# A change to a kernel

A Trainium2 kernel in Tile. Each change is traced through the code before it is run; then its result is given, and at the end why.

## The inputs

From the reference program:

~~~python
D_MODEL = 1024
BATCH = 1
SEQ = 256
DEPTH = 2
N_MIXERS = 2
N_MAMBA = (DEPTH + 1) // 2
N_MOBA = DEPTH // 2
SSM_EXPAND = 2
SSM_D_INNER = SSM_EXPAND * D_MODEL
SSM_HEAD_DIM = 64
SSM_HEADS = SSM_D_INNER // SSM_HEAD_DIM
SSM_GROUPS = 8
SSM_HEADS_PER_GROUP = SSM_HEADS // SSM_GROUPS
SSM_STATE = 128
SSM_CONV = 4
SSM_CHUNK = 256
SSM_CONV_DIM = SSM_D_INNER + 2 * SSM_GROUPS * SSM_STATE
SSM_IN_DIM = SSM_D_INNER + SSM_CONV_DIM + SSM_HEADS
ATTN_HEAD_DIM = 64
ATTN_HEADS = D_MODEL // ATTN_HEAD_DIM
MOBA_BLOCK = 256
MOBA_TOPK = 3
MOBA_Q_CHUNK = 16
ALIBI_MAX_BIAS = 8.0
D_FF = 2816
RMS_EPS = 1e-6
N_CONV_LAYERS = (DEPTH + N_MIXERS - 1) // N_MIXERS
N_NSA_LAYERS = DEPTH // N_MIXERS
CONV_WIDTH = 31
N_HEADS = 16
HEAD_DIM = 64
N_KV = 4
GROUP = N_HEADS // N_KV
ROT_DIM = HEAD_DIM // 4
ROPE_THETA = 500000.0
CMP_LEN = 32
CMP_STRIDE = 16
CMP_HIDDEN = 256
SEL_LEN = 64
SEL_TOPK = 16
WINDOW = 512
Q_BLOCK = 128
FFN_CONV_WIDTH = 3
EPS = 1e-6
PROJ_COLS = sum(PROJ_SIZES)
def setup_inputs(seed=0):
    out = dict(first_inputs(seed))
    for name, value in second_inputs(seed + 1).items():
        if name != "x":
            out[name + "_2"] = value
    return out
def setup_inputs(seed=0):
    import zlib
    import numpy as np
    out = dict(_drawn_inputs(seed))
    spreads = {}
    factors = {'ssm_conv_b': 6.036,
     'ssm_d': 4.882,
     'ssm_norm_w': 2.967,
     'conv_b_pw1_2': 3.838,
     'conv_ln_b_2': 4.021,
     'nsa_q_norm_2': 8.0,
     'nsa_kc_norm_2': 8.0,
     'nsa_ks_norm_2': 8.0,
     'nsa_kw_norm_2': 8.0,
     'nsa_pe_k_2': 8.0,
     'ffn_b_dw_2': 4.318}
    for name, (base, spread) in spreads.items():
        noise = np.random.default_rng([zlib.crc32(name.encode()), seed]).standard_normal(out[name].shape)
        drawn = base * np.exp(spread * noise) if base else spread * noise
        out[name] = __import__('jax').numpy.asarray(drawn.astype(out[name].dtype))
    for name, factor in factors.items():
        out[name] = (out[name] * factor).astype(out[name].dtype)
    return out
~~~

## The kernel

This version passes the check below. Parts that the changes do not touch are left out, as marked.

~~~python
import math
from contextlib import ExitStack
import numpy as np
import concourse.bass as bass
import concourse.tile as tile
from concourse import mybir
F32 = mybir.dt.float32
F32R = mybir.dt.float32r
BF16 = mybir.dt.bfloat16
I32 = mybir.dt.int32
AF = mybir.ActivationFunctionType
ALU = mybir.AluOpType
AX = mybir.AxisListType
PSUM = bass.MemoryType.PSUM
P = 128
T = 256
NT = T // P
D = 1024
KT = D // P
DFF = 2816
NPAIR = DFF // 256
PIECE = 1024
CHUNK = 2 * PIECE
RAW_BUFS = 3
HL_BUFS = 6
EPS = 1e-6
class Weights:
    def __init__(self, K, plan):
# ... lines 29 to 38 stand in the diff
        self.ready = {}
# ... lines 40 to 83 stand in the diff
            self._one()
        r = self.ready.pop(self.nw_get)
# ... lines 86 to 94 stand in the diff
                    fn()
                else:
                    nxt.append((c - 1, fn))
            self.deferred = nxt
    def defer(self, c, fn):
        self.deferred.append((c, fn))
class Kern:
    def __init__(self, tc, ins, ctx):
        self.tc, self.nc, self.ins = tc, tc.nc, ins
        nc = self.nc
        e = ctx.enter_context
        self.const = e(tc.tile_pool(name="const", bufs=1))
        self.raw_p = e(tc.tile_pool(name="raw_p", bufs=RAW_BUFS))
        self.hl_p = e(tc.tile_pool(name="hl_p", bufs=HL_BUFS))
        self.big = e(tc.tile_pool(name="big", bufs=1))
        self.work = e(tc.tile_pool(name="work", bufs=2))
        self.small = e(tc.tile_pool(name="small", bufs=2))
        self.ps_d = e(tc.tile_pool(name="ps_d", bufs=1, space=PSUM))
        self.ps_g = e(tc.tile_pool(name="ps_g", bufs=1, space=PSUM))
        self.ps_t = e(tc.tile_pool(name="ps_t", bufs=2, space=PSUM))
# ... lines 115 to 122 left out
        self.rows = self.mod_ctx.enter_context(tc.tile_pool(name="rows", bufs=2))
# ... lines 124 to 131 left out
        return self.ps_t.tile([P, 512], F32, name="tr", tag="tr")
# ... lines 133 to 139 left out
    def rsqrt(self, w, n=1, mul=1.0):
# ... lines 141 to 149 left out
        for it, ww in enumerate((w, w4[:], w16[:])):
# ... lines 151 to 160 left out
            y2 = self.small.tile([np_, n], F32, name=f"rs_y{it}", tag=f"rs_y{it}_{n}", bufs=(4 if it == 2 else 2))
# ... lines 162 to 173 left out
    def bcast_row(self, name, pool=None, n=D, tag=None):
        t = (pool or self.rows).tile([P, n], F32, name=tag or name, tag=tag or name)
        src = self.ins[name]
        self.nc.gpsimd.dma_start(out=t[:], in_=src.partition_broadcast(P))
        return t
    def mod_start(self, m):
        self.mods[m] = {"acc": {}}
    def mod_piece(self, m, sec, kt, raw):
        nc = self.nc
        st = self.mods.setdefault(m, {})
        if kt == 0:
            acc = self.rows.tile([P, D], F32, name="macc", tag="macc", bufs=1)
            nc.gpsimd.memset(acc[:], 0.0)
            nc.gpsimd.dma_start(out=acc[0:1, :], in_=self.ins["mod_b"][m:m + 1, sec * D:(sec + 1) * D])
            st["acc"] = acc
        acc = st["acc"]
        nc.vector.scalar_tensor_tensor(acc[:], raw, self.c_act[:, kt:kt + 1], acc[:], op0=ALU.mult, op1=ALU.add)
        if kt == KT - 1:
# ... lines 192 to 197 stand in the diff
                ps = self.pst()
                nc.tensor.matmul(ps[:], self.ones_r[:], hi[:], start=True, stop=False)
                nc.tensor.matmul(ps[:], self.ones_r[:], lo[:], start=False, stop=True)
                if sec == 0:
                    nc.vector.scalar_tensor_tensor(row[:, s], ps[:], 1.0, row[:, s], op0=ALU.add, op1=ALU.mult)
                else:
                    nc.scalar.activation(row[:, s], ps[:], AF.Copy,
                                         scale=(0.5 if sec == 2 and m % 3 != 1 else 1.0))
            for hf in range(2):
                s = slice(hf * 512, (hf + 1) * 512)
                hi = self.rows.tile([P, 512], F32R, name="mhi", tag="mhi")
                lo = self.rows.tile([P, 512], F32R, name="mlo", tag="mlo")
                nc.scalar.activation(hi[:], acc[:, s], AF.Copy)
                nc.vector.tensor_tensor(lo[:], acc[:, s], hi[:].bitcast(F32), op=ALU.subtract)
                if m == self.m0 and sec < 2:
                    fin(hf, hi, lo)
                else:
                    self.W.defer(2 + hf, lambda hf=hf, hi=hi, lo=lo: fin(hf, hi, lo))
    def norm_rows(self, t, a_row, s_row, rstd=None):
        nc = self.nc
        xa = self.x[:, t, :]
        if rstd is None:
            rstd = self.row_stats(xa)
        if rstd is False:
            rstd = 1.0
        hs = []
        for hf in range(2):
# ... lines 225 to 227 left out
            if s_row is not None:
                nc.vector.tensor_tensor(h[:], h[:], s_row[:, s], op=ALU.add)
            hs.append(h)
# ... lines 231 to 248 left out
    def resid(self, t, hf, ps, gate_row, scale=None):
        nc = self.nc
        s = slice(hf * 512, (hf + 1) * 512)
        xs = self.x[:, t, s]
        if gate_row is None:
            if scale is None:
                nc.vector.tensor_tensor(xs, ps, xs, op=ALU.add)
            else:
                nc.vector.scalar_tensor_tensor(xs, ps, scale, xs, op0=ALU.mult, op1=ALU.add)
            return
        tmp = self.work.tile([P, 512], F32, name="rtmp", tag="rtmp", bufs=1)
        if scale is None:
            nc.vector.tensor_tensor(tmp[:], ps, gate_row[:, s], op=ALU.mult)
        else:
            nc.vector.scalar_tensor_tensor(tmp[:], ps, scale, gate_row[:, s], op0=ALU.mult, op1=ALU.mult)
        nc.vector.tensor_tensor(xs, tmp[:], xs, op=ALU.add)
    def ffn(self, m, prep, post):
        nc, W = self.nc, self.W
        gate = lambda: self.mods[m]["m_g"]
# ... lines 268 to 273 stand in the diff
            nc.scalar.activation(sg[:], gu[:, 0:256], AF.Silu)
            h = wk.tile([P, 256], F32, name="hid", tag="hid", bufs=3)
            nc.vector.tensor_tensor(h[:], sg[:], gu[:, 256:512], op=ALU.mult)
            return h
        def trans(hs, jp):
            ps = self.pst()
            hi = wk.tile([P, 2, T], F32R, name="hidhi", tag="hidhi")
            lo = wk.tile([P, 2, T], F32R, name="hidlo", tag="hidlo")
            for t in range(NT):
                for q in range(2):
                    self.transpose(ps[:, q * T + t * P: q * T + (t + 1) * P], hs[t][:, q * P:(q + 1) * P])
            f = lambda a: a.rearrange("p a b -> p (a b)")
            nc.scalar.activation(f(hi[:]), ps[:], AF.Copy)
            nc.vector.tensor_tensor(f(lo[:]), ps[:], f(hi[:]).bitcast(F32), op=ALU.subtract)
            hid[jp] = (hi, lo)
        def down(acc, jp, q, piece, ts):
            hi, lo = hid[jp]
            for t in ts:
                for hf in range(2):
# ... lines 293 to 295 left out
                    last = jp == NPAIR - 1 and q == 1
                    self.mm3(acc[t * 2 + hf][:], (hi[:, q, k], lo[:, q, k]), (piece[0][:, s], piece[1][:, s]),
                             first, last)
# ... lines 299 to 304 left out
        for jp in range(NPAIR):
# ... lines 306 to 308 left out
            if skew:
                ps = []
                for t in range(NT):
                    if jp == 0:
                        prep(t)
                    for i in range(4):
                        if t == 0:
                            ps.append(W.get())
# ... lines 317 to 320 left out
            else:
                for i in range(4):
                    pc = W.get()
# ... lines 324 to 331 left out
            elif jp < NPAIR - 1:
                for q in range(2):
                    pc = W.get()
                    down(acc, jp - 1, q, pc, range(NT))
                    W.done()
                trans(hs, jp)
            else:
                pcs = [W.get() for _ in range(2)]
                for q in range(2):
                    down(acc, jp - 1, q, pcs[q], [0])
                trans(hs, jp)
                pcs += [W.get() for _ in range(2)]
                for q in range(2):
                    down(acc, jp, q, pcs[2 + q], [0])
                for hf in range(2):
                    self.resid(0, hf, acc[hf][:], gate())
                post(0)
                for q in range(2):
                    down(acc, jp - 1, q, pcs[q], [1])
                    W.done()
                for q in range(2):
                    down(acc, jp, q, pcs[2 + q], [1])
                    W.done()
# ... lines 355 to 360 stand in the diff
        ctx = ExitStack()
        e = ctx.enter_context
        sb = e(tc_pool(self, "ssm_sb", 1))
        pa = ExitStack()
        wa = pa.enter_context(tc_pool(self, "ssm_a", 2))
        dr = e(self.tc.tile_pool(name="ssm_dr", bufs=1, space=bass.MemoryType.DRAM))
        G, R, HD = 8, 4, 64
        vec = nc.vector
        def small_in(nm, shape, src, bcast=False):
            t = sb.tile(shape, F32, name=nm)
            nc.gpsimd.dma_start(out=t[:], in_=src)
            return t
        cw = small_in("cw", [P, 32, 4], ins["ssm_conv_w"])
        cb = small_in("cb", [P, 32], ins["ssm_conv_b"])
        nw = small_in("nw", [P, 16], ins["ssm_norm_w"])
        vecs = sb.tile([P, 3, 32], F32, name="ssm_vecs")
        nc.gpsimd.dma_start(out=vecs[:].rearrange("p a b -> p (a b)"), in_=ins["ssm_vecs"].broadcast_to([P, 96]))
        tri = small_in("tri3", [P, 3 * P], ins["tri3"])
        x_tok = sb.tile([P, NT, 2048], F32, name="x_tok")
        cbm = sb.tile([P, G, 3 * P], F32, name="cbm")
        dt = sb.tile([P, NT, 32], F32, name="dt")
        acum = sb.tile([P, NT, 32], F32, name="acum")
        acumT = sb.tile([32, T], F32, name="acumT")
        ssq = sb.tile([P, NT, G], F32, name="ssq")
        scr = dr.tile([32, T], F32, name="scr")
        pc = W.get()
# ... lines 387 to 394 left out
        tl = lambda nm: sb.tile([P, NT, 32], F32, name=nm)
# ... lines 396 to 447 left out
        for g in range(G):
            for j in range(4):
                pc = W.get()
# ... lines 451 to 458 left out
                nc.scalar.activation(a[:], ps[:, 0:T], AF.Identity, scale=cw[:, ch, 3:4], bias=cb[:, ch:ch + 1])
# ... lines 460 to 503 left out
        def z_proj(i):
            g2 = [self.psg(0), self.psg(1)]
            for p4 in range(4):
                pc = W.get()
# ... lines 508 to 543 left out
        def y_trans(g):
# ... lines 545 to 549 left out
            for q in range(2):
                hi = wk.tile([P, T], F32R, name="yhi", tag="yhi", bufs=4)
                lo = wk.tile([P, T], F32R, name="ylo", tag="ylo", bufs=4)
# ... lines 553 to 555 left out
                vec.scalar_tensor_tensor(lo[:], src, sc, hi[:].bitcast(F32), op0=ALU.mult, op1=ALU.subtract)
                yT[2 * g + q] = (hi, lo)
        acc = None
        def wout(k, pc, ts):
            hi, lo = yT[k]
            for t in ts:
                for hf in range(2):
                    s = slice(hf * 512, (hf + 1) * 512)
                    tt = slice(t * P, (t + 1) * P)
                    self.mm3(acc[t * 2 + hf][:], (hi[:, tt], lo[:, tt]), (pc[0][:, s], pc[1][:, s]), k == 0, k == 15)
        x_trans(G - 1)
        pa.close()
        wk = e(tc_pool(self, "ssm_b", 2))
        prep_g(0)
        prep_g(1)
        for i in range(4):
# ... lines 572 to 576 left out
            if i < 3:
                prep_g(2 * i + 2)
                prep_g(2 * i + 3)
            if i > 0:
                for k in range(4 * i - 4, 4 * i):
                    wout(k, W.get(), range(NT))
                    W.done()
            y_trans(2 * i)
            y_trans(2 * i + 1)
        w2 = self.small.tile([P, NT], F32, name="yss", tag="yss")
        vec.tensor_reduce(w2[:], ssq[:], axis=AX.X, op=ALU.add)
        vec.tensor_scalar(w2[:], w2[:], float(2048 * EPS), None, op0=ALU.add)
        rstd = self.rsqrt(w2[:], NT, math.sqrt(2048.0))
        pcs = [W.get() for _ in range(4)]
        for t in range(NT):
            for q in range(4):
                wout(12 + q, pcs[q], [t])
                if t == NT - 1:
                    W.done()
# ... lines 596 to 601 stand in the diff
        for qt, sl in enumerate((slice(0, P), slice(P, 3 * P))):
            nc.vector.tensor_tensor_reduce(p[:, sl], bias[:, sl], ps[:, sl], 1.0, 3.0e38, ALU.add, ALU.min,
                                           mn[:, qt:qt + 1])
            nc.scalar.activation(p[:, sl], p[:, sl], AF.Exp, scale=-1.0, bias=mn[:, qt:qt + 1],
                                 accum_out=sm[:, qt:qt + 1])
    def p_trans(self, wk, p, on_act):
        nc = self.nc
        ps = self.pst()
        for b in range(3):
            self.transpose(ps[:, b * P:(b + 1) * P], p[:, b * P:(b + 1) * P])
        pt = wk.tile([P, 3 * P], F32, name="PT", tag="PT", bufs=4)
        if on_act:
            nc.scalar.activation(pt[:], ps[:, 0:3 * P], AF.Copy)
        else:
            nc.vector.tensor_copy(pt[:], ps[:, 0:3 * P])
        return pt
    def pv(self, pt, v0, v1, o0, o1):
        mm = self.nc.tensor.matmul
# ... lines 620 to 622 left out
    def rows_T(self, wk, o, name):
        nc = self.nc
        ps = self.pst()
        for t in range(NT):
            self.transpose(ps[:, t * P:(t + 1) * P], o[:, t, :])
        hi = wk.tile([P, T], F32R, name=name + "h", tag=name + "h", bufs=8)
        lo = wk.tile([P, T], F32R, name=name + "l", tag=name + "l", bufs=8)
        nc.scalar.activation(hi[:], ps[:, 0:T], AF.Copy)
        nc.vector.tensor_tensor(lo[:], ps[:, 0:T], hi[:].bitcast(F32), op=ALU.subtract)
        return hi, lo
    def out_mm(self, acc, kt, last, pc, pair, ts):
        for t in ts:
            tt = slice(t * P, (t + 1) * P)
            for hf in range(2):
                s = slice(hf * 512, (hf + 1) * 512)
                self.mm3(acc[t * 2 + hf][:], (pair[0][:, tt], pair[1][:, tt]), (pc[0][:, s], pc[1][:, s]),
                         kt == 0, kt == last)
    def moba(self, m, go, post):
        nc, W, ins = self.nc, self.W, self.ins
        vec = nc.vector
# ... lines 643 to 648 stand in the diff
        v_tok = sb.tile([P, NT, D], F32, name="v_tok")
        qT, kT, pr, oT, otok = {}, {}, {}, {}, {}
        for t in range(NT):
            go(t)
        def v_proj(i):
            g2 = [self.psg(0), self.psg(1)]
            for p4 in range(4):
                pc = W.get()
                for t in range(NT):
                    for kk in range(2):
                        k = p4 * 2 + kk
                        s = slice(kk * 512, (kk + 1) * 512)
                        self.mm3(g2[t][:], self.hTs(k, t), (pc[0][:, s], pc[1][:, s]), k == 0, k == KT - 1)
                W.done()
            for t in range(NT):
                nc.scalar.activation(v_tok[:, t, i * 512:(i + 1) * 512], g2[t][:], AF.Copy)
        def qk_proj(p):
            for j in range(2):
                pc = W.get()
# ... lines 668 to 679 left out
        def scores(p):
# ... lines 681 to 683 left out
            for e in range(2):
# ... lines 685 to 694 left out
                pr[p].append(pp)
# ... lines 696 to 725 left out
        pcs = []
        for kt in range(4):
            pc = W.get()
            if kt == 0:
                acc = [self.psd(b) for b in range(4)]
            self.out_mm(acc, kt, 7, pc, oT[kt], range(NT))
            W.done()
            if kt == 0:
                attend2(7, *st)
                o_trans(6)
            if kt == 1:
                o_trans(7)
        pcs = [W.get() for _ in range(4)]
        for t in range(NT):
            for q in range(4):
                self.out_mm(acc, 4 + q, 7, pcs[q], oT[4 + q], [t])
                if t == NT - 1:
                    W.done()
# ... lines 744 to 749 stand in the diff
        vec, act = nc.vector, nc.scalar
# ... lines 751 to 756 stand in the diff
        cols = sb.tile([P, 5, KT], F32, name="conf_cols")
        nc.gpsimd.dma_start(out=cols[:], in_=ins["conf_cols"])
        ba, bg, bd, lg, lb = (cols[:, i, :] for i in range(5))
        wd = sb.tile([P, KT, NTAP], F32, name="conf_wd")
        nc.gpsimd.dma_start(out=wd[:], in_=ins["conf_wd"])
        b2 = sb.tile([P, D], F32, name="conf_b2")
        nc.gpsimd.dma_start(out=b2[:], in_=ins["conf_b2"].broadcast_to([P, D]))
        wdh = sb.tile([P, KT, NPE], F32R, name="conf_wdh")
        wdl = sb.tile([P, KT, NPE], F32R, name="conf_wdl")
        vec.tensor_copy(wdh[:], wd[:, :, 0:NPE])
        vec.tensor_tensor(wdl[:], wd[:, :, 0:NPE], wdh[:].bitcast(F32), op=ALU.subtract)
        u_tok = sb.tile([P, NT, D], F32, name="u_tok")
        stats = sb.tile([P, NT, 2, 6], F32, name="bnst")
        for t in range(NT):
            go(t)
        for t in range(NT):
            nc.gpsimd.tensor_tensor(self.x[:, t, :], self.x[:, t, :], b2[:], op=ALU.add)
        st = {}
        def proj(c):
            ps = [self.psd((c % 2) * 2 + j) for j in range(2)]
            for j in (1, 0):
                pc = W.get()
# ... lines 779 to 785 left out
                else:
# ... lines 787 to 791 left out
                    lo = wk.tile([P, PAD + T], F32R, name="ulo", tag="ulo")
                    act.activation(hi[:], u[:], AF.Copy)
                    vec.tensor_tensor(lo[:], u[:], hi[:].bitcast(F32), op=ALU.subtract)
                    st[c] = (u, hi, lo)
# ... lines 796 to 805 left out
        def conv(c):
            u, hi, lo = st.pop(c)
            dh, dl = diag.pop(c)
            ps = self.psg(c % 2)
            for i in range(NPE):
                s = slice(i, i + T)
                self.mm3(ps[:, 0:T], (dh[:, i, :], dl[:, i, :]), (hi[:, s], lo[:, s]), i == 0, i == NPE - 1)
# ... lines 813 to 846 left out
            r = self.rsqrt(w[:])
            for hf in range(2):
                s = u_tok[:, t, hf * 512:(hf + 1) * 512]
                vec.tensor_scalar(s, s, mv[:, 0:1], r, op0=ALU.subtract, op1=ALU.mult)
        for c2 in range(KT // 2):
            ps = self.pst()
            for q in range(2):
                for t in range(NT):
                    c = c2 * 2 + q
                    self.transpose(ps[:, q * T + t * P:q * T + (t + 1) * P], u_tok[:, t, c * P:(c + 1) * P])
            for q in range(2):
                c = c2 * 2 + q
                s32 = wk.tile([P, T], F32, name="s32", tag="sig")
                act.activation(s32[:], ps[:, q * T:(q + 1) * T], AF.Silu, scale=lg[:, c:c + 1], bias=lb[:, c:c + 1])
                hi = sb.tile([P, T], F32R, name=f"shi{c}")
                lo = sb.tile([P, T], F32R, name=f"slo{c}")
                vec.tensor_copy(hi[:], s32[:])
                vec.tensor_tensor(lo[:], s32[:], hi[:].bitcast(F32), op=ALU.subtract)
# ... lines 865 to 870 stand in the diff
        for k in early:
            pc = W.get()
            self.out_mm(acc, k, nk - 1, pc, pairs[k], range(NT))
            W.done()
            if hook:
                hook(k)
        k0 = nk - 4
        pcs = [W.get() for _ in range(4)]
        for t in range(NT):
            for q in range(4):
                self.out_mm(acc, k0 + q, nk - 1, pcs[q], pairs[k0 + q], [t])
                if t == NT - 1:
                    W.done()
            for hf in range(2):
                self.resid(t, hf, acc[t * 2 + hf][:], gate_row)
            post(t)
    def cffn(self, li, prep, post):
        nc, W, ins = self.nc, self.W, self.ins
# ... lines 889 to 894 stand in the diff
        hid = {}
        def evac(gu, t):
            av = wk.tile([P, 512], F32, name="av", tag="av", bufs=3)
            act.activation(av[:], gu[:], AF.Copy, scale=prep.rstd[t])
            return av
        def trans(avs, o):
            ps = self.pst()
            for t in range(NT):
                for q in range(2):
                    self.transpose(ps[:, q * T + t * P:q * T + (t + 1) * P],
                                   avs[t][:, o + q * P:o + (q + 1) * P])
            return ps
        def conv(jp, pa):
            c = wk.tile([P, 2, T], F32, name="cfc", tag="cfc")
            for q in range(2):
                j = 2 * jp + q
                act.activation(c[:, q, :], pa[:, q * T:(q + 1) * T], AF.Identity, scale=cw[:, j, 2:3],
                               bias=cw[:, j, 3:4])
                for sft in (1, 2):
                    vec.scalar_tensor_tensor(c[:, q, sft:], pa[:, q * T:(q + 1) * T - sft], cw[:, j, 2 - sft:3 - sft],
                                             c[:, q, sft:], op0=ALU.mult, op1=ALU.add)
            cf = c[:].rearrange("p a b -> p (a b)")
            act.activation(cf, cf, AF.Silu)
            return cf
        def gate_mul(jp, cf, pv):
            hi = wk.tile([P, 2, T], F32R, name="hidhi", tag="hidhi")
            lo = wk.tile([P, 2, T], F32R, name="hidlo", tag="hidlo")
            f = lambda a: a.rearrange("p a b -> p (a b)")
            vec.tensor_tensor(cf, cf, pv[:], op=ALU.mult)
            act.activation(f(hi[:]), cf, AF.Copy)
# ... lines 925 to 930 stand in the diff
        def down(acc, jp, q, piece, ts):
            hi, lo = hid[jp]
            for t in ts:
                k = slice(t * P, (t + 1) * P)
                for hf in range(2):
                    s = slice(hf * 512, (hf + 1) * 512)
                    self.mm3(acc[t * 2 + hf][:], (hi[:, q, k], lo[:, q, k]), (piece[0][:, s], piece[1][:, s]),
                             jp == 0 and q == 0, jp == NPAIR - 1 and q == 1)
        def gu_mm(gu, piece, i, t):
            for kk in range(2):
                k = i * 2 + kk
                s = slice(kk * 512, (kk + 1) * 512)
                self.mm3(gu[:], self.hTs(k, t), (piece[0][:, s], piece[1][:, s]), k == 0, k == KT - 1)
        acc = None
        for jp in range(NPAIR):
            g = [self.psg(0), self.psg(1)]
            avs = [None] * NT
            if jp == 0 or jp == NPAIR - 1:
                ps = []
                for t in range(NT):
                    if jp == 0:
                        prep.go(t)
                    for i in range(4):
                        if t == 0:
                            ps.append(W.get())
# ... lines 956 to 959 left out
            else:
                for i in range(4):
                    pc = W.get()
# ... lines 963 to 967 left out
            last = jp == NPAIR - 1
            pcs = []
            for q in range(2):
                if jp:
                    pcs.append(W.get())
                    down(acc, jp - 1, q, pcs[q], [0] if last else range(NT))
                    if not last:
# ... lines 975 to 981 left out
            if last:
                pcs += [W.get() for _ in range(2)]
                for t in range(NT):
                    if t:
                        for q in range(2):
                            down(acc, jp - 1, q, pcs[q], [t])
                            W.done()
                    for q in range(2):
                        down(acc, jp, q, pcs[2 + q], [t])
                        if t:
                            W.done()
                    for hf in range(2):
                        self.resid(t, hf, acc[t * 2 + hf][:], gate)
                    post(t)
    def nsa(self, prep, post):
        nc, W, ins = self.nc, self.W, self.ins
        vec, act, pool = nc.vector, nc.scalar, nc.gpsimd
        ctx = ExitStack()
        sb = ctx.enter_context(self.tc.tile_pool(name="nsa_sb", bufs=1))
# ... lines 1001 to 1006 stand in the diff
            t = sb.tile(shape, F32, name=nm)
            n = int(np.prod(shape[1:]))
            flat = t[:] if len(shape) == 2 else t[:].rearrange(
                "p " + " ".join("abc"[:len(shape) - 1]) + " -> p (" + " ".join("abc"[:len(shape) - 1]) + ")")
            pool.dma_start(out=flat, in_=ins[nm].broadcast_to([P, n]) if bcast else ins[nm])
            return t
        pe = load("nsa_pe", [P, 2, 16])
        gr = load("nsa_g", [P, 4, HD], True)
        rope = load("nsa_rope", [P, NT, 2, 16])
        w2 = load("nsa_w2", [P, 4, HD])
        cmask = load("nsa_cmask", [P, NG, NT * HD])
        mask3 = load("nsa_mask3", [P, 3 * P])
        valid = load("nsa_valid", [P, NT])
        vec.tensor_scalar(gr[:, 0, :], gr[:, 0, :], -(HD ** -0.5), None, op0=ALU.mult)
        v_sw = [sb.tile([P, NT, NG * HD], F32, name=f"v_sw{i}") for i in range(2)]
        kT = [sb.tile([P, NG, T], F32, name=f"kT{i}") for i in range(2)]
        qnT = sb.tile([P, 8, T], F32, name="qnT")
        qrT = sb.tile([P, 8, T], F32, name="qrT")
        gt = sb.tile([P, NT, NH * 3], F32, name="gates")
        vc2 = sb.tile([P, HD], F32, name="vc2")
        kcT = sb.tile([P, HD], F32, name="kcT")
# ... lines 1028 to 1030 left out
        def proj(n=512):
            g2 = [self.psg(0), self.psg(1)]
            for p4 in range(4 if n == 512 else 1):
                pc = W.get()
# ... lines 1035 to 1056 left out
        Z = {}
        def make_z(j):
# ... lines 1059 to 1079 left out
            lo = pa.tile([P, 16, HD], F32R, name="zlo", tag="zlo", bufs=1)
# ... lines 1081 to 1083 left out
            vec.tensor_tensor(lo[:].rearrange("p k n -> p (k n)"), zf, hf_.bitcast(F32), op=ALU.subtract)
            Z[j] = (hi, lo)
        u_of = {}
        def mlp1(j):
            g2 = [self.psg(0), self.psg(1)]
            hi, lo = Z.pop(j)
            for i in range(4):
                pc = W.get()
                for kk in range(4):
                    k = i * 4 + kk
                    for o in range(2):
                        s = slice(kk * 256 + o * P, kk * 256 + (o + 1) * P)
                        self.mm3(g2[o][:, 0:HD], (pc[0][:, s], pc[1][:, s]), (hi[:, k, :], lo[:, k, :]),
# ... lines 1097 to 1294 left out
        wk = ctx.enter_context(self.tc.tile_pool(name="nsa_wk", bufs=2))
        acc = None
        pcm = None
        for p in range(8):
            if p % 2 == 0:
                pcm = cmp_scores(p // 2)
            st = attend(p - 1) if p >= 1 else None
            scores(p)
            if p == 1:
                q_trans(1)
            if p % 2 == 0:
                cmp_trans(p // 2, pcm)
            if p >= 2:
                o_trans(p - 2)
            if p >= 1:
                attend2(p - 1, st)
            if p >= 4:
                if p == 4:
                    acc = [self.psd(b) for b in range(4)]
                self.out_mm(acc, p - 4, 7, W.get(), oT[p - 4], range(NT))
                W.done()
        st = attend(7)
        attend2(7, st)
# ... lines 1318 to 1336 stand in the diff
        for m in ms:
            for sec in range(3):
# ... lines 1339 to 1345 stand in the diff
            arr = ins["w_" + nm]
# ... lines 1347 to 1354 stand in the diff
            for j, c in enumerate(ws):
                plan.append(c)
                while put < n_mod and put < (j + 1) * n_mod / span:
                    plan.append(mods.pop(0))
                    put += 1
        K.W = W = Weights(K, plan)
        c_col = K.const.tile([P, KT], F32, name="c_col")
        nc.sync.dma_start(out=c_col[:], in_=ins["c"])
        nc.sync.dma_start(out=K.x[:], in_=ins["x"].rearrange("(t p) d -> p t d", p=P))
        K.c_act = K.const.tile([P, KT], F32, name="c_act")
        W.load(RAW_BUFS)
        nc.scalar.activation(K.c_act[:], c_col[:], AF.Silu)
        rs0 = [K.row_stats(K.x[:, t, :]) for t in range(NT)]
        W.fill()
        class Prep:
            def __init__(self, nm, rstd=None):
                self.nm, self.rstd0 = nm, rstd
                self.hr, self.rstd = {}, {}
            def load(self, pool):
                rows = {"conf": ("final_g", "mix_g0"), "cffn0": ("ffn_g0",), "nsa": ("mix_g1",),
                        "cffn1": ("ffn_g1",)}.get(self.nm, ())
                self.rows = []
                for r in rows:
                    t = pool.tile([P, D], F32, name="row_" + r)
                    nc.gpsimd.dma_start(out=t[:], in_=ins[r].broadcast_to([P, D]))
                    self.rows.append(t)
            def pre(self, t):
                x = K.x[:, t, :]
# ... lines 1383 to 1388 stand in the diff
                    nc.vector.scalar_tensor_tensor(x, x, r1, gf[:], op0=ALU.mult, op1=ALU.mult)
                    self.hr[t] = K.norm_rows(t, gm, None, K.row_stats(x))
                else:
                    self.hr[t] = K.norm_rows(t, self.rows[0], None, False)
                    self.rstd[t] = K.row_stats(x)
            __call__ = pre
            def go(self, t):
                K.to_hT(t, self.hr.pop(t))
        class Store:
            def load(self, pool):
                pass
            def __call__(self, t):
                nc.sync.dma_start(out=out[t * P:(t + 1) * P, :], in_=K.x[:, t, :])
        def run_stage(i):
            nm = stages[i]
            pr, nxt = preps[i], (preps[i + 1] if i + 1 < len(stages) else Store())
            if nm.startswith("ffn"):
                K.ffn(MOD_OF[nm], pr.go, nxt)
            elif nm == "ssm":
                K.ssm(MOD_OF[nm], pr.go, nxt)
            elif nm == "moba":
                K.moba(MOD_OF[nm], pr.go, nxt)
            elif nm == "conf":
                K.conformer(pr.go, nxt)
            elif nm.startswith("cffn"):
                K.cffn(int(nm[4:]), pr, nxt)
            elif nm == "nsa":
                K.nsa(pr, nxt)
        preps = [Prep(s, rs0 if i == 0 else None) for i, s in enumerate(stages)]
        preps[0].load(K.const)
        for t in range(NT):
            preps[0](t)
        for i in range(len(stages)):
            if stages[i] not in MOD_OF:
                K.mod_ctx.close()
            run_stage(i)
def seg_cols(nm):
# ... lines 1426 to 1429 left out
    if nm == "moba":
        return [32 * 1024]
    if nm == "conf":
        return [24 * 1024]
    if nm == "nsa":
        return [4 * 1024, 384, 32 * 1024]
def widths(nm):
    out = []
    for tot in seg_cols(nm):
        while tot > 0:
            out.append(min(CHUNK, tot))
            tot -= out[-1]
    return out
def chunked(segs):
    parts = []
    for blocks in segs:
        cat = np.concatenate(blocks, axis=1)
        for o in range(0, cat.shape[1], CHUNK):
            parts.append(np.ascontiguousarray(cat[:, o:o + CHUNK]).ravel())
# ... lines 1449 to 1464 left out
def ssm_blocks(win, wout):
    bl = []
    for g in range(8):
        for c0 in (4096 + g * P, 5120 + g * P, 2048 + 2 * g * P, 2048 + (2 * g + 1) * P):
            bl.append(colblock(win, c0, P))
# ... lines 1470 to 1473 left out
def moba_blocks(wqkv, wout):
    bl = []
    for p in range(8):
        if p % 4 == 0:
            bl.append(colblock(wqkv, 2 * D + (p // 4) * 512, 512))
        bl += [colblock(wqkv, p * P, P), colblock(wqkv, D + p * P, P)]
    return [bl + [wout[k * P:(k + 1) * P] for k in range(8)]]
def prepare(inp, stages):
# ... lines 1482 to 1498 left out
    for nm in stages:
# ... lines 1500 to 1508 left out
        if nm == "moba":
# ... lines 1510 to 1514 left out
        if nm == "conf":
# ... lines 1516 to 1532 left out
        if nm == "nsa":
# ... lines 1534 to 1550 left out
            a["nsa_rope"] = rp.reshape(NT, P, 32).transpose(1, 0, 2).reshape(P, NT * 32)
            a["nsa_w2"] = np.concatenate([inp[n][0].reshape(2, P, 64).transpose(1, 0, 2).reshape(P, P)
                                          for n in ("nsa_ck_w2_2", "nsa_cv_w2_2")], axis=1)
            big = f32(1e30)
            pos = np.arange(T)
            n = np.arange(16)
            ok = (n[None, :] < 15) & (n[None, :] * 16 + 31 <= pos[:, None])
            cm = np.full((T, 4, 4, 16), big, f32)
            for g in range(4):
                cm[:, g, g, :] = np.where(ok, f32(0), big)
            a["nsa_cmask"] = cm.reshape(NT, P, 4, 64).transpose(1, 2, 0, 3).reshape(P, 4 * NT * 64)
            a["nsa_valid"] = (pos >= 31).astype(f32).reshape(NT, P).T
            i = np.arange(P)
            dg = np.where(i[None, :] <= i[:, None], f32(0), big).astype(f32)
            a["nsa_mask3"] = np.concatenate([dg, np.zeros((P, P), f32), dg], axis=1)
    return {k: np.ascontiguousarray(v) for k, v in a.items()}
def build(arrays, stages, manual=True):
    import concourse.bacc as bacc
    nc = bacc.Bacc("TRN2", target_bir_lowering=False, num_devices=1)
# ... lines 1570 to 1576 stand in the diff
        else:
            emit(tc, ins, out, stages)
    return nc
def kernel(**inputs):
    from concourse.bass_utils import run_bass_kernel_spmd
    inp = {k: np.asarray(v) for k, v in inputs.items()}
    arrays = prepare(inp, ORDER)
    nc = build(arrays, ORDER)
    r = run_bass_kernel_spmd(nc, [{f"in_{n}_dram": a for n, a in arrays.items()}], core_ids=[0])
    return r.results[0]["out_0_dram"].reshape(1, T, D)
~~~

## The check

Each version is built for the chip and then run in the instruction-level simulator with its race detector on. The run must end, and the outputs must be finite and agree with the reference within bounds. A version can fail by a data race, a semaphore race, a deadlock, NaN or inf, wrong values, a read of memory that it has not written, or a refusal by the build. The simulator fills memory that was never written with NaN and refuses most reads of bytes that still belong to an earlier tile. Tile gives a tile its slot at its first write; tiles of one tag take their slots in the order in which the code first writes them, while other ready work may be reordered; a deadlock over slots is found when the kernel is built.

## Change 1, to the kernel above

~~~diff
--- before.py
+++ after.py
@@ -29,10 +29,11 @@
         self.K = K
         self.plan = plan
         self.pieces = []
-        for ci, (ap, width, kind) in enumerate(plan):
+        for ci, (ap, width, kind, held) in enumerate(plan):
             offs = list(range(0, width, PIECE))
             for o in offs:
-                self.pieces.append((ci, o, min(PIECE, width - o), kind, o == offs[-1]))
+                self.pieces.append((ci, o, min(PIECE, width - o), kind, held, o == offs[-1]))
+        self.held = [bool(p[4]) for p in self.pieces if p[3] is None]
         self.raw = {}
         self.nload = 0
         self.nproc = 0
@@ -40,44 +41,44 @@
         self.nw_proc = 0
         self.nw_get = 0
         self.nw_done = 0
+        self.in_ring = 0
         self.deferred = []
-        self.mod_cb = None
-        self.total_w = sum(1 for p in self.pieces if p[3] is None)
+        self.held_pool = None
     def load(self, upto):
         K = self.K
         while self.nload < min(upto, len(self.plan)):
-            ap, width, kind = self.plan[self.nload]
+            ap, width, _, _ = self.plan[self.nload]
             t = K.raw_p.tile([P, CHUNK], F32, name="raw", tag="raw")
             K.nc.sync.dma_start(out=t[:, :width], in_=ap)
             self.raw[self.nload] = t
             self.nload += 1
     def _one(self):
         K, nc = self.K, self.K.nc
-        ci, o, w, kind, last = self.pieces[self.nproc]
+        ci, o, w, kind, held, last = self.pieces[self.nproc]
         self.load(ci + 1)
         raw = self.raw[ci]
         if kind is None:
-            hi = K.hl_p.tile([P, PIECE], F32R, name="whi", tag="whi")
-            lo = K.hl_p.tile([P, PIECE], F32R, name="wlo", tag="wlo")
+            pool, sfx, bufs = (self.held_pool, "x", held) if held else (K.hl_p, "", HL_BUFS)
+            hi = pool.tile([P, PIECE], F32R, name="whi", tag="whi" + sfx, bufs=bufs)
+            lo = pool.tile([P, PIECE], F32R, name="wlo", tag="wlo" + sfx, bufs=bufs)
             nc.scalar.activation(hi[:, :w], raw[:, o:o + w], AF.Copy)
             nc.vector.tensor_tensor(lo[:, :w], raw[:, o:o + w], hi[:, :w].bitcast(F32), op=ALU.subtract)
             self.ready[self.nw_proc] = (hi, lo)
             self.nw_proc += 1
+            self.in_ring += not held
         else:
             kind(raw[:, o:o + w], o // PIECE)
         if last:
             del self.raw[ci]
             self.load(ci + 1 + RAW_BUFS)
         self.nproc += 1
-    def fill(self, limit=None):
-        n = 0
+    def fill(self):
         while self.nproc < len(self.pieces):
-            if self.pieces[self.nproc][3] is None:
-                if self.nw_proc - self.nw_done >= HL_BUFS:
-                    break
-                if limit is not None and n >= limit:
-                    break
-                n += 1
+            _, _, _, kind, held, _ = self.pieces[self.nproc]
+            if kind is None and (self.held_pool is None if held else self.in_ring >= HL_BUFS):
+                break
+            if kind is not None and not kind(None, 0):
+                break
             self._one()
     def get(self):
         while self.nw_get not in self.ready:
@@ -86,9 +87,10 @@
         self.nw_get += 1
         return r
     def done(self, n=1):
-        self.nw_done += n
         for _ in range(n):
-            self.fill(1)
+            self.in_ring -= not self.held[self.nw_done]
+            self.nw_done += 1
+            self.fill()
             nxt = []
             for c, fn in self.deferred:
                 if c <= 0:
@@ -192,6 +194,7 @@
             nm = ("m_a", "m_s", "m_g")[sec]
             row = st[nm] = self.rows.tile([P, D], F32, name=nm, tag=nm, bufs=max(sec, 1))
             if sec == 0:
+                self.rows_free = False
                 nc.gpsimd.dma_start(out=row[:], in_=self.ins["norm_g"][m:m + 1, :].broadcast_to([P, D]))
             def fin(hf, hi, lo):
                 s = slice(hf * 512, (hf + 1) * 512)
@@ -268,6 +271,7 @@
         hid = {}
         pool = self.tc.tile_pool(name=f"ffn{m}", bufs=2)
         wk = pool.__enter__()
+        W.held_pool = wk
         post.load(wk)
         def evac(gu, jp, t):
             sg = wk.tile([P, 256], F32, name="sg", tag="sg")
@@ -355,6 +359,7 @@
                 for hf in range(2):
                     self.resid(1, hf, acc[2 + hf][:], gate())
                 post(1)
+        W.held_pool = None
         pool.__exit__(None, None, None)
     def ssm(self, m, go, post):
         nc, W, ins = self.nc, self.W, self.ins
@@ -596,6 +601,7 @@
             for hf in range(2):
                 self.resid(t, hf, acc[t * 2 + hf][:], self.mods[m]["m_g"], scale=rstd[:, t:t + 1])
             post(t)
+        W.held_pool = None
         ctx.close()
     def softmax_head(self, ps, bias, p, mn, sm):
         nc = self.nc
@@ -643,6 +649,7 @@
         ctx = ExitStack()
         sb = ctx.enter_context(self.tc.tile_pool(name="moba_sb", bufs=1))
         wk = ctx.enter_context(self.tc.tile_pool(name="moba_wk", bufs=2))
+        W.held_pool = sb
         NH, HD = 16, 64
         dist = sb.tile([P, 3 * P], F32, name="dist")
         nc.gpsimd.dma_start(out=dist[:], in_=ins["dist3"])
@@ -744,6 +751,7 @@
             for hf in range(2):
                 self.resid(t, hf, acc[t * 2 + hf][:], self.mods[m]["m_g"])
             post(t)
+        W.held_pool = None
         ctx.close()
     def conformer(self, go, post):
         nc, W, ins = self.nc, self.W, self.ins
@@ -751,6 +759,7 @@
         ctx = ExitStack()
         sb = ctx.enter_context(self.tc.tile_pool(name="conf_sb", bufs=1))
         wk = ctx.enter_context(self.tc.tile_pool(name="conf_wk", bufs=2))
+        W.held_pool = sb
         post.load(sb)
         NTAP, PAD = 31, 30
         NPE = CONF_PE_TAPS
@@ -865,6 +874,7 @@
                 sT[c] = (hi, lo)
         acc = [self.psd(b) for b in range(4)]
         self.out_proj(acc, sT, range(4), None, post)
+        W.held_pool = None
         ctx.close()
     def out_proj(self, acc, pairs, early, gate_row, post, hook=None, nk=KT):
         W = self.W
@@ -889,6 +899,7 @@
         vec, act = nc.vector, nc.scalar
         ctx = ExitStack()
         wk = ctx.enter_context(self.tc.tile_pool(name=f"cffn{li}", bufs=2))
+        W.held_pool = wk
         post.load(wk)
         cw = wk.tile([P, 2 * NPAIR, 4], F32, name="cf_w", bufs=1)
         nc.gpsimd.dma_start(out=cw[:].rearrange("p a b -> p (a b)"), in_=ins["cffn_cols"][li])
@@ -925,6 +936,7 @@
             vec.tensor_tensor(f(lo[:]), cf, f(hi[:]).bitcast(F32), op=ALU.subtract)
             hid[jp] = (hi, lo)
         self.glu_loop(prep, evac, trans, conv, gate_mul, hid, None, post)
+        W.held_pool = None
         ctx.close()
     def glu_loop(self, prep, evac, trans, conv, gate_mul, hid, gate, post):
         W = self.W
@@ -1001,6 +1013,7 @@
         qp = ctx.enter_context(self.tc.tile_pool(name="nsa_q", bufs=2))
         pa_ctx = ExitStack()
         pa = pa_ctx.enter_context(self.tc.tile_pool(name="nsa_a", bufs=2))
+        W.held_pool = sb
         post.load(sb)
         NH, HD, NG = 16, 64, 4
         def load(nm, shape, bcast=False):
@@ -1318,19 +1331,28 @@
         o_trans(6)
         o_trans(7)
         self.out_proj(acc, oT, (), None, post)
+        W.held_pool = None
         ctx.close()
 def tc_pool(K, name, bufs):
     return K.tc.tile_pool(name=name, bufs=bufs)
+HELD = {"ffn0": 4, "ffn1": 4, "ffn2": 4, "ffn3": 4, "moba": 2, "conf": 4, "cffn0": 4, "nsa": 0, "cffn1": 4}
 MOD_SHARE = {"ffn0": 16, "ssm": 12, "ffn1": 12, "ffn2": 13, "moba": 11}
 MOD_OF = {"ffn0": 0, "ssm": 1, "ffn1": 2, "ffn2": 3, "moba": 4, "ffn3": 5}
 ORDER = ["ffn0", "ssm", "ffn1", "ffn2", "moba", "ffn3", "conf", "cffn0", "nsa", "cffn1"]
 CONF_PE_TAPS = 10
+TCARGS = {}
 def emit(tc, ins, out, stages):
     nc = tc.nc
     with ExitStack() as ctx:
         K = Kern(tc, ins, ctx)
         K.mods = {}
-        mcb = lambda m, sec, k0: (lambda raw, i: K.mod_piece(m, sec, k0 + i, raw))
+        K.rows_free = True
+        def mcb(m, sec, k0):
+            def cb(raw, i):
+                if raw is None:
+                    return sec > 0 or k0 < 6 or K.rows_free
+                K.mod_piece(m, sec, k0 + i, raw)
+            return cb
         mod_chunks = []
         ms = [MOD_OF[s] for s in stages if s in MOD_OF]
         K.m0 = ms[0] if ms else -1
@@ -1339,7 +1361,7 @@
                 for k0, n in ((0, 2), (2, 2), (4, 2), (6, 2)):
                     off = ((m * 3 + sec) * KT + k0) * P * D
                     mod_chunks.append((ins["mod_w"][off:off + n * P * D].rearrange("(p c) -> p c", p=P), n * D,
-                                       mcb(m, sec, k0)))
+                                       mcb(m, sec, k0), False))
         plan = mod_chunks[:8]
         mods = mod_chunks[8:]
         for i, nm in enumerate(stages):
@@ -1347,8 +1369,12 @@
             off = 0
             ws = []
             for w in widths(nm):
-                ws.append((arr[off:off + P * w].rearrange("(p c) -> p c", p=P), w, None))
+                ws.append((arr[off:off + P * w].rearrange("(p c) -> p c", p=P), w, None, False))
                 off += P * w
+            n_held = HELD.get(nm, 0)
+            if n_held:
+                k = n_held // 2
+                ws[-k:] = [w[:3] + (n_held,) for w in ws[-k:]]
             n_mod = min(len(mods), MOD_SHARE.get(nm, 0) if i + 1 < len(stages) else len(mods))
             span = len(ws) - 5
             put = 0
@@ -1383,6 +1409,7 @@
                 if self.nm in MOD_OF:
                     md = K.mods[MOD_OF[self.nm]]
                     self.hr[t] = K.norm_rows(t, md["m_a"], md["m_s"], self.rstd0 and self.rstd0[t])
+                    K.rows_free = t == NT - 1
                 elif self.nm == "conf":
                     gf, gm = self.rows
                     r1 = K.row_stats(x)
@@ -1570,7 +1597,7 @@
     ins = {n: nc.dram_tensor(f"in_{n}_dram", a.shape, mybir.dt.from_np(a.dtype), kind="ExternalInput").ap()
            for n, a in arrays.items()}
     out = nc.dram_tensor("out_0_dram", (T, D), F32, kind="ExternalOutput").ap()
-    with tile.TileContext(nc) as tc:
+    with tile.TileContext(nc, **TCARGS) as tc:
         if manual:
             with tc.manual_schedule():
                 emit(tc, ins, out, stages)
~~~

### Trace

1. The diff, in order.
- `Weights.__init__`: plan tuples get a fourth field `held`, pieces get six fields, and `self.held` lists the flag per weight piece.
- `in_ring` and `held_pool` are new; `mod_cb` and `total_w` go.
- `_one`: a held piece takes tags `whix`/`wlox` from `held_pool` with `bufs=held`; others keep `whi`/`wlo` with 6.
- `fill`: loses its limit. It stops on a full ring, on a held piece with no pool, or on a modulation callback that answers false.
- `done`: per-piece `in_ring` accounting.
- `mod_piece`, `mcb`, `Prep.pre`: flag `rows_free`.
- Stages: `held_pool` is set at entry and cleared before the pool closes. ssm only clears it.
- `HELD`, the plan tail, and an empty `TCARGS`.

2. Tuple shapes. `mod_chunks` appends `(ap, n * D, mcb(...), False)`, and weights append `(…, w, None, False)`. The tail is rebuilt by `w[:3] + (n_held,)`, four fields again. `load` unpacks four. Pieces are `(ci, o, w, kind, held, last)`; `_one` unpacks six, and `fill` reads `_, _, _, kind, held, _`. `self.held` uses `p[3]` for kind and `p[4]` for held. All indices agree. Printed callers of `fill` are `W.fill()` and `done`, neither with an argument.

3. Number of held tiles against slots. For ffn0, `n_held = 4`, so `k = 2` chunks. moba has `32 * 1024` columns, 16 chunks of 2048; `k = 1` gives 2 pieces in 2 slots. conf has 12 chunks; 2 chunks give 4 pieces. The ffn column list is left out, but the loop gets 4 gate/up pieces and 2 down pieces per pair, 66 in all, so 33 full chunks. Each held tag is written exactly `bufs` times in its pool, so no held tile ever waits for a slot of its own tag.

4. Does a held piece ever reach `_one` while `held_pool` is None or belongs to another stage? `fill` breaks on None. Processing of the next stage runs ahead by at most 6 ring pieces, because `self.in_ring >= HL_BUFS` breaks. Each stage with held pieces has far more than 6 unheld ones before them: moba 30, conf 20, ffn 62. The held ones are therefore met only while their own stage runs, after its `W.held_pool = ...`. Each is also fetched by that stage's own gets before the clear, so none outlives its pool.

5. Ring count. ffn0 start: `fill` processes pieces until `in_ring` is 6. The first skewed pair gets 4 with none done, leaving 2 ready; later dones each drop the count by one and `fill` tops it up. Middle trip: one get, one done, one new conversion. Last pair: 4 gate/up pieces, then `pcs` of 2 and 2, which are exactly the 4 held pieces. As the gate/up pieces are done, the ring takes the next stage's first pieces, without taking a slot that the four down pieces occupy.
Could `get` force a seventh ring tile? It calls `_one` only when nothing is ready, and then all ring tiles are ones already fetched, at most 4 in the printed code. A seventh is out of reach. For moba's final four, two are ring and two held; for nsa all four are ring.

6. Accounting in `done`. `self.held[self.nw_done]` is read before the increment, so done number i matches piece i, and pieces are got and done in stream order. In the last ffn pair the dones come as jp-1 q0, q1, then jp q0, q1, the same as the gets. Tile releases follow actual accesses, so the count only guides trace order.

7. Can a modulation row be overwritten too early, or wait on a later reader? `m_a` and `m_s` have one slot each. `mod_piece` writes `m_a` at sec 0, kt 7. The callback answers `sec > 0 or k0 < 6 or K.rows_free`. First trip: `rows_free` starts True; the chunk with k0 = 6 passes both pieces, because False is set inside the second piece. `preps[0](1)` sets it True. During ffn0 the mods are 4 chunks of m0 sec 2, then 12 of m1; m1 sets the flag False, and `post(1)` sets it True after both `norm_rows` calls have been traced. The readers of the old row precede the next write.

8. Middle case, moba, the tightest. ffn2 takes 13 chunks: 12 of m4 and one of m5. moba takes 11, with `span = 16 - 5 = 11`, one mod per weight chunk. Its third is m5 sec 0 k0 = 6, after 3 weight chunks, that is 6 pieces. Look-ahead from ffn2 fills 6 pieces and then meets this callback, possibly before `post(1)`. It returns False and `fill` stops. Can `get` then force it? The six pieces before it are ready, and ffn2's own four down pieces were already converted ahead of them. After `post(1)` the flag is True, and the first `done` of moba goes on. The forced path is not taken with the flag False.

9. The unlimited `fill` and the deferred `fin`: could two sections end before the first section's `fin` is traced? `mhi` and `mlo` have two slots, both filled by one section; a third write would need the deferred matmuls first, which would be a cycle. `fin` runs within a few dones. In moba, sections end four chunks, 8 weight pieces, apart. After the blocked mod the ring is already full, so each done admits one weight piece. Seven or eight dones lie between section ends, and 3 or 4 suffice. For ffn0, 16 mods over 28 chunks are sparser. The largest burst, a ring refill of 6 pieces, is below 8. This one closes on the spacing in the plan.

10. Are rows complete before use? All mods lie before the last 5 chunks, so about 10 pieces follow. The last `fin` is traced well before `post(0)`. `macc` has one slot; its readers `hi` and `lo` are traced in the same call as the last accumulation, not deferred, so the m5 memset in ffn2 waits only on earlier work. The final modulation piece is consumed in moba, before `mod_ctx.close()` at conf.

11. Operands and raw buffers. Held conversions are the same ACT copy and Vector subtract into SBUF, fp32 data, with starts at multiples of 4 bytes, which the Trainium skill's SBUF page requires. `lo` reads `hi` across engines; Tile draws that wait. `load(ci + 1 + RAW_BUFS)` still allows three raw tiles beyond the one just read.

12. Space. Four held pairs add 4 × 2 × 4 KiB = 32 KiB to ffn, conf and cffn; moba adds 16 KiB. In ffn the printed tiles of `wk` come to about 13 KiB, plus 16 KiB of rows in ffn3. With ring 48, raw 24 and rows about 28 KiB, the sum stays below the roughly 208 KiB the Trainium skill's SBUF page gives. The `work`, `big` and `const` tiles are partly left out, so the total cannot be formed; moba likewise.

13. Weighing. No write ahead of a reader and no slot cycle was found. The riskiest new access is the early `m_a` write by look-ahead; `return sec > 0 or k0 < 6 or K.rows_free` closes it. The remaining risk is the unsummable space in ffn3 or moba, then an unseen use of a removed name. The forecast is that the version passes.

Verdict before the run: it passes the check (chance of passing: 83 in 100).

### Result

The version passed the check.

## Why change 1 passed

A near version deadlocked:

~~~text
DeadlockException: Deadlock detected!
Tile m_a_7493 (needed by I-7494, InstDMACopy from kernel.py::195) is waiting for a slot of tag 'm_a' (without tag= or offset=, a tile's tag is its name) of pool 'rows' (bufs=1); all of that tag's slots are held by m_a_6271.
Tile raw_7730 (needed by I-7731, InstDMACopy from kernel.py::52) is waiting for a slot of tag 'raw' (without tag= or offset=, a tile's tag is its name) of pool 'raw_p' (bufs=3); all of that tag's slots are held by raw_7467, raw_7489, raw_7503.
[cut]
~~~

From that version to this one:

~~~diff
--- before.py
+++ after.py
@@ -77,4 +77,6 @@
             _, _, _, kind, held, _ = self.pieces[self.nproc]
             if kind is None and (self.held_pool is None if held else self.in_ring >= HL_BUFS):
+                break
+            if kind is not None and not kind(None, 0):
                 break
             self._one()
@@ -193,4 +195,5 @@
             row = st[nm] = self.rows.tile([P, D], F32, name=nm, tag=nm, bufs=max(sec, 1))
             if sec == 0:
+                self.rows_free = False
                 nc.gpsimd.dma_start(out=row[:], in_=self.ins["norm_g"][m:m + 1, :].broadcast_to([P, D]))
             def fin(hf, hi, lo):
@@ -1344,5 +1347,11 @@
         K = Kern(tc, ins, ctx)
         K.mods = {}
-        mcb = lambda m, sec, k0: (lambda raw, i: K.mod_piece(m, sec, k0 + i, raw))
+        K.rows_free = True
+        def mcb(m, sec, k0):
+            def cb(raw, i):
+                if raw is None:
+                    return sec > 0 or k0 < 6 or K.rows_free
+                K.mod_piece(m, sec, k0 + i, raw)
+            return cb
         mod_chunks = []
         ms = [MOD_OF[s] for s in stages if s in MOD_OF]
@@ -1401,4 +1410,5 @@
                     md = K.mods[MOD_OF[self.nm]]
                     self.hr[t] = K.norm_rows(t, md["m_a"], md["m_s"], self.rstd0 and self.rstd0[t])
+                    K.rows_free = t == NT - 1
                 elif self.nm == "conf":
                     gf, gm = self.rows
~~~

The easiest place to break is the one-slot tag `m_a`. Each modulation's row is written by `mod_piece` at section 0, `kt == KT - 1`, and read by `norm_rows` when the preceding stage calls `post(t)`, or, for the first stage, in `preps[0](t)`. `fill` no longer has a limit per call, and held pieces no longer count in the ring; without the callback's test only a full ring or a held piece with no pool stops it.

At the end of ffn2 the ring holds moba's first 6 pieces. The next plan entry is modulation 5's section 0 chunk with `k0 = 6`, because ffn2 takes 13 modulation chunks and moba interleaves one per weight chunk. Processing it there would issue the new `m_a` before `post(0)` or `post(1)` has issued the readers of the old one.

`return sec > 0 or k0 < 6 or K.rows_free`, tested by `if kind is not None and not kind(None, 0):`, stops `fill` until `K.rows_free = t == NT - 1` turns true.

The near version lacks exactly these lines. Its message shows `m_a_7493`, needed by the row's DMA, waiting on `m_a_6271`; a `raw` tile waits for a slot too, and the printed part does not say why. That the stuck row is modulation 5's is likely; the message does not name it. The message and the pool give the single slot and its holder; that the slot is not free until every reader of its tile has been issued and done is how Tile releases a tile.

On a chip. No chip run of this version is shown, and a pass in the simulator leaves that open.

The trace in hindsight. The forecast was right. Step 8 decided it: it placed the `k0 = 6` chunk after 3 weight chunks, 6 pieces, with the flag False. Step 7 supplied the order of flag and readers. Recounted: 66 ffn pieces and a span of 28, 16 moba chunks and a span of 11, 32 KiB of held tiles, 28 KiB of rows, and `fin` after 3 or 4 dones.

Step 3's ffn piece count was inferred from the loop, since the column list is left out. Step 5's limit of 4 fetched pieces covers only printed gets. Step 12 left the space total open; the pass settles that it fits. It also agrees with step 9, which had closed the question of the two `mhi` and `mlo` slots by the spacing in the plan.

To carry over. When a change lets a prefetch loop in Tile run further ahead, find each single-slot tile that the prefetched work writes, and check that the last reader of its previous contents is written earlier in the code at the tightest stage boundary.
